# A change to a kernel

A Trainium2 kernel in Tile. Each change is traced through the code before it is run; then its result is given, and at the end why.

## The inputs

From the reference program:

~~~python
D_MODEL = 1024
BATCH = 1
SEQ = 1024
DEPTH = 1
GRID_W = 64
CTX_LEN = 256
RET_HEADS = 8
RET_QK_DIM = 64
RET_V_DIM = 128
RET_QK_WIDTH = RET_HEADS * RET_QK_DIM
RET_V_WIDTH = RET_HEADS * RET_V_DIM
CHUNK = 128
ROPE_BASE = 10000.0
FOURIER_GROUPS = 4
FOURIER_GROUP_DIM = 128
FOURIER_WIDTH = FOURIER_GROUPS * FOURIER_GROUP_DIM
Q_OFF = 0
K_OFF = Q_OFF + RET_QK_WIDTH
V_OFF = K_OFF + RET_QK_WIDTH
G_OFF = V_OFF + RET_V_WIDTH
F_OFF = G_OFF + RET_V_WIDTH
IN_COLS = F_OFF + FOURIER_WIDTH
N_BRANCHES = 2
FFN_DIM = 2816
CONV_W = 3
N_MOD = 6
EPS = 1e-6
kernel_name = "hybrid_retention_fourier_convffn_dit_block"
_drawn_inputs = setup_inputs
def setup_inputs(seed: int = 0) -> dict:
    key = jax.random.key(seed)
    ks = jax.random.split(key, 24)
    def nrm(k, shape, scale):
        return jax.random.normal(k, shape, jnp.float32) * scale
    d = D_MODEL
    base_decay = jnp.log(-jnp.log1p(-(2.0 ** (-5.0 - jnp.arange(RET_HEADS, dtype=jnp.float32)))))
    return {
        "x": nrm(ks[0], (BATCH, SEQ, d), 1.0),
        "c": nrm(ks[1], (BATCH, d), 1.0),
        "ctx": nrm(ks[2], (BATCH, CTX_LEN, d), 1.0),
        "c_ctx": nrm(ks[3], (d,), 1.0),
        "w_mod": nrm(ks[4], (DEPTH, d, N_MOD * d), 0.5 * d ** -0.5),
        "b_mod": nrm(ks[5], (DEPTH, N_MOD * d), 0.01),
        "norm1_w": 1.0 + nrm(ks[6], (DEPTH, d), 0.05),
        "w_in": nrm(ks[7], (DEPTH, d, IN_COLS), d ** -0.5),
        "ret_decay_f": base_decay[None] + nrm(ks[8], (DEPTH, RET_HEADS), 0.1),
        "ret_decay_b": base_decay[None] + nrm(ks[9], (DEPTH, RET_HEADS), 0.1),
        "w_ret_out": nrm(ks[10], (DEPTH, RET_V_WIDTH, d), RET_V_WIDTH ** -0.5),
        "w_four_out": nrm(ks[11], (DEPTH, FOURIER_WIDTH, d), FOURIER_WIDTH ** -0.5),
        "w_branch_gate": nrm(ks[12], (DEPTH, d, N_BRANCHES * d), d ** -0.5),
        "b_branch_gate": nrm(ks[13], (DEPTH, N_BRANCHES * d), 0.01),
        "w_out": nrm(ks[14], (DEPTH, d, d), d ** -0.5),
        "norm2_w": 1.0 + nrm(ks[15], (DEPTH, d), 0.05),
        "w_up": nrm(ks[16], (DEPTH, d, 2 * FFN_DIM), d ** -0.5),
        "conv_w": nrm(ks[17], (DEPTH, CONV_W, 2 * FFN_DIM), CONV_W ** -0.5),
        "conv_b": nrm(ks[18], (DEPTH, 2 * FFN_DIM), 0.01),
        "w_down": nrm(ks[19], (DEPTH, FFN_DIM, d), FFN_DIM ** -0.5),
        "final_norm_w": 1.0 + nrm(ks[20], (d,), 0.05),
    }
def setup_inputs(seed=0):
    import zlib
    import numpy as np
    out = dict(_drawn_inputs(seed))
    spreads = {}
    factors = {'b_mod': 4.894, 'norm1_w': 4.289, 'b_branch_gate': 33.104, 'norm2_w': 3.36, 'conv_b': 8.0}
    for name, (base, spread) in spreads.items():
        noise = np.random.default_rng([zlib.crc32(name.encode()), seed]).standard_normal(out[name].shape)
        drawn = base * np.exp(spread * noise) if base else spread * noise
        out[name] = __import__('jax').numpy.asarray(drawn.astype(out[name].dtype))
    for name, factor in factors.items():
        out[name] = (out[name] * factor).astype(out[name].dtype)
    return out
~~~

## The kernel

This version passes the check below. Parts that the changes do not touch are left out, as marked.

~~~python
from contextlib import ExitStack
import concourse.bass as bass
import concourse.tile as tile
from concourse import mybir
from concourse.masks import make_identity
from concourse._compat import with_exitstack
F32 = mybir.dt.float32
F32R = mybir.dt.float32r
I32 = mybir.dt.int32
AF = mybir.ActivationFunctionType
ALU = mybir.AluOpType
PSUM = bass.MemoryType.PSUM
DRAM = bass.MemoryType.DRAM
P = 128
D = 1024
L = 1024
LC = 256
KD = D // P
NT = L // P
H = 8
QK = 64
FF = 2816
NF = FF // P
NH = NF // 2
EPS = 1e-6
GRID_W = 64
T4 = 17
ONACT = (1,1,0,0)
MODS = (2, 2, 2, 2)
ONPOOL = (3,5)
SPLIT_U = ((1, 0),)
LOG2E = 1.4426950408889634
MAGIC = 12582912.0
LN2_HI = -0.693359375
LN2_LO = 2.12194440e-4
EXP_C = [1.0, 0.5, 1.0 / 6, 1.0 / 24, 1.0 / 120, 1.0 / 720, 1.0 / 5040]
@with_exitstack
def tile_block(ctx: ExitStack, tc: tile.TileContext, a: dict, out: bass.AP):
    nc = tc.nc
    V, S, T, G = nc.vector, nc.scalar, nc.tensor, nc.gpsimd
    dma = nc.sync.dma_start
    def tt(out, in0, in1, op):
        V.tensor_tensor(out=out, in0=in0, in1=in1, op=op)
    def tsc(out, in0, s1, op0, s2=None, op1=None):
        if op1 is None:
            V.tensor_scalar(out=out, in0=in0, scalar1=s1, scalar2=None, op0=op0)
        else:
            V.tensor_scalar(out=out, in0=in0, scalar1=s1, scalar2=s2, op0=op0, op1=op1)
    def stt(out, in0, s, in1, op0, op1):
        V.scalar_tensor_tensor(out=out, in0=in0, scalar=s, in1=in1, op0=op0, op1=op1)
    ADD, SUB, MUL = ALU.add, ALU.subtract, ALU.mult
    const = ctx.enter_context(tc.tile_pool(name="const", bufs=1))
    wps = ctx.enter_context(ExitStack())
    wp = wps.enter_context(tc.tile_pool(name="wp", bufs=2, side="right"))
    ops = ctx.enter_context(ExitStack())
    ap = ops.enter_context(tc.tile_pool(name="ap", bufs=4))
    dr = ctx.enter_context(tc.tile_pool(name="dr", bufs=1, space=DRAM))
    ident = const.tile([P, P], F32, name="ident")
    make_identity(nc, ident)
    silrow = const.tile([P, D], F32, name="silrow")
    modc = const.tile([P, 4, KD], F32, name="modc")
    sel = const.tile([P, 2], F32, name="sel")
    bmodc = const.tile([P, 6, KD], F32, name="bmodc")
    norms = const.tile([P, 2, KD], F32, name="norms")
    a1 = const.tile([P, KD, 2], F32, name="a1")
    b1 = const.tile([P, KD, 2], F32, name="b1")
    a2 = const.tile([P, KD], F32, name="a2")
    b2 = modc[:, 2, :]
    bbg = const.tile([P, 16], F32, name="bbg")
    convw = const.tile([P, 2 * NF, 3], F32, name="convw")
    convb = const.tile([P, 2 * NF], F32, name="convb")
    mhalf = const.tile([P, 4], F32, name="mhalf")
    epsc = const.tile([P, 1], F32, name="epsc")
    ycx = silrow[:, :LC]
    ones = const.tile([P, 256], F32, name="ones")
    V.memset(mhalf, -0.5)
    V.memset(epsc, EPS)
    r_d = dr.tile([H, P, L], F32, name="r_d")
    sr_d = dr.tile([KD, P, L], F32, name="sr_d")
    t_d = dr.tile([KD, P, L], F32, name="t_d")
    g_d = [dr.tile([1, L], F32, name=f"g_d{i}") for i in range(2)]
    def split(hi, lo, src):
        S.copy(hi, src)
        tt(lo, src, hi.bitcast(F32), SUB)
    def wload(w, i, name, scale=None, pool=None):
        hi, lo = ((pool or wp).tile([P, 2048], F32R, tag=f"w{n}", name=f"{name}{i}{n}") for n in ("hi", "lo"))
        for s in range(2):
            raw = wp.tile([P, 1024], F32, tag="wraw", bufs=3, name=f"{name}{i}r{s}")
            dma(raw, w[i, s])
            if scale is not None:
                tt(raw, raw, scale, MUL)
            c = slice(s * 1024, s * 1024 + 1024)
            split(hi[:, c], lo[:, c], raw)
        return hi, lo
    def wload_k(w, i, name, k=KD, scale=None, pool=None):
        return view(wload(w, i, name, scale, pool), "p (k n) -> p k n", k=k)
    def mm3(o, l, r, first, last):
        T.matmul(o, l[0], r[0], start=first, stop=False)
        T.matmul(o, l[0], r[1], start=False, stop=False)
        T.matmul(o, l[1], r[0], start=False, stop=last)
    def view(w, rest, **kw):
        return tuple(t.rearrange(rest, **kw) for t in w)
    def pick(w, *idx):
        return tuple(t[idx] for t in w)
    ALL = slice(None)
    def blk(i, n=P):
        return slice(i * n, i * n + n)
    pst = ctx.enter_context(ExitStack())
    pr = [pst.enter_context(tc.tile_pool(name="pr0", bufs=2, space=PSUM))]
    kps = ctx.enter_context(ExitStack())
    kp = kps.enter_context(tc.tile_pool(name="kp", bufs=1, space=PSUM))
    rcount = [0]
    def mmt(name):
        return pm[0].tile([P, 1024], F32, tag="mm", name=name)
    halves = []
    def half():
        if not halves:
            for i in (0, 1):
                ps = rt(f"half{i}")
                halves.extend((ps[:, :256], ps[:, 256:]))
        halves.append(halves.pop(0))
        return halves[-1]
    pm = []
    def rt(name):
        rcount[0] += 1
        return pr[rcount[0] % len(pr)].tile([P, 512], F32, tag="r", name=name)
    def mod_cols(pool, sil, w, j):
        ps = half()
        for s in range(2):
            raw = pool.tile([P, 1024], F32, tag="mraw", bufs=8, name=f"m1_{j}r{s}")
            dma(raw, w[j, s])
            for q in range(4):
                T.matmul(ps[32 * q:32 * q + 32, :], sil[:, 4 * s + q, :], raw[:, blk(q, 256)],
                         start=(s == 0), stop=(s == 1), tile_position=(0, 32 * q))
        rows = pool.tile([P, 256], F32, tag="mrows", bufs=2, name=f"m1_{j}rows")
# ... lines 136 to 142 left out
    def mod_dot(i):
        raw = wp.tile([P, 1024], F32, tag="wraw", bufs=3, name=f"mt{i}")
        dma(raw, a["wmT"][i])
        q, j = divmod(i, KD)
        acc = const.tile([P, 2], F32, tag="modh", bufs=2, name=f"mh{i}")
        for h in range(2):
            c = blk(h, 512)
            V.scalar_tensor_tensor(out=raw[:, c], in0=raw[:, c], scalar=1.0, in1=silrow[:, c], op0=MUL, op1=MUL,
                                   accum_out=acc[:, h:h + 1])
        stt(modc[:, q, j:j + 1], acc[:, 0:1], acc[:, 1:2], bmodc[:, 2 + q, j:j + 1], ADD, ADD)
        if j == KD - 1:
            if q == 1:
                stt(a2, modc[:, 1, :], 1.0, norms[:, 1, :], ADD, MUL)
            elif q != 2:
                ps = rt(f"gt{q}")
                T.transpose(out=ps[0:KD, 0:P], in_=modc[:, q, :], identity=ident)
                row = const.tile([KD, P], F32, tag="grow", name=f"gr{q}")
                S.copy(row, ps[0:KD, 0:P])
                dma(g_d[q // 3].rearrange("a (k p) -> (a k) p", p=P), row)
    def t2(pool, name, n=512, dt=F32, tag="t2"):
        return pool.tile([P, 512], dt, tag=tag, bufs=T2[tag], name=name)[:, :n]
# ... lines 164 to 176 left out
    def rstd_bc(pool, slices, n, name, y=None):
# ... lines 178 to 186 left out
        if y is None:
            y = pool.tile([P, n], F32, name=f"y{name}")
# ... lines 189 to 196 left out
    def h_slice(src, y, hi, lo, k, col, on_act):
        m, b = a1[:, k, col:col + 1], b1[:, k, col:col + 1]
        if on_act:
            tt(src, src, y, MUL)
            S.activation(src, src, AF.Identity, bias=b, scale=m)
            split(hi, lo, src)
        else:
            stt(src, src, m, y, MUL, MUL)
            S.activation(hi, src, AF.Identity, bias=b)
            stt(lo, src, b, hi.bitcast(F32), ADD, SUB)
    hT = [tuple(ap.tile([P, KD, 512], F32R, tag="A", name=f"h{t}{n}") for n in "hl") for t in range(2)]
    T2 = {"t2": 5}
    with tc.tile_pool(name="sp", bufs=1) as sp:
        xh = [sp.tile([P, KD, 512], F32, name=f"xh{t}") for t in range(2)]
        ccs = sp.tile([P, KD, 2], F32, name="ccs")
        sil = sp.tile([P, KD, 32], F32, name="sil")
# ... lines 213 to 216 left out
        V.memset(ones[:, 128:256], 1.0 / 32)
        w0 = [None] * KD
        groups = [(g // 2, blk(g % 2, 256), (2 * g, 2 * g + 1)) for g in range(4)]
        def load_x(g):
            t, c, _ = groups[g]
            for q in range(2):
                dma(xh[t][:, blk(q, 4), c], a["xT"][2 * g + q].rearrange("p (k n) -> p k n", k=4))
        def x_slices(g):
            t, c, _ = groups[g]
            return [xh[t][:, k, c] for k in range(KD)]
        w0t = [tuple(wp.tile([P, 4, 512], F32R, tag=f"w{n}", name=f"w0{i}{n}") for n in ("hi", "lo")) for i in range(2)]
        def load_w0(q):
            raw = wp.tile([P, 1024], F32, tag="wraw", bufs=3, name=f"w0r{q}")
            dma(raw, a["w_qkv0"][q // 2, q % 2])
            raw = raw.rearrange("p (k n) -> p k n", k=2)
            for k in range(2):
                w0[2 * q + k] = pick(w0t[q // 2], ALL, 2 * (q % 2) + k)
            ks = slice(2 * (q % 2), 2 * (q % 2) + 2)
            split(w0t[q // 2][0][:, ks], w0t[q // 2][1][:, ks], raw)
        def k_step(k, n, ps):
            mm3(ps, pick(hT[n // 4], ALL, k, blk(n % 4)), w0[k], k == 0, k == KD - 1)
        def h_step(g, k):
            t, c, _ = groups[g]
            h_slice(xh[t][:, k, c], ys[g], hT[t][0][:, k, c], hT[t][1][:, k, c], k, 0, ONACT[g])
        def k_steps(g, k):
            for n in groups[g][2]:
                k_step(k, n, psk[n])
        def mod(k):
            if k < KD:
                mod_cols(sp, sil, a["wm1"], k)
                if k % 2 == 0:
                    load_w0(k // 2)
        def rms(g):
            c = groups[g][1]
            return rstd_bc(sp, x_slices(g), c.stop - c.start, f"x{g}")
        psk = [kp.tile([P, 512], F32, name=f"pk{n}") for n in range(6)]
# ... lines 253 to 277 left out
        for k in range(1, KD):
# ... lines 279 to 287 left out
            if k == 4:
                cs = [sp.tile([P, 4, 256], F32, tag="mraw", bufs=8, name=f"cs{i}") for i in range(2)]
# ... lines 290 to 305 left out
    with tc.tile_pool(name="rp", bufs=1) as rp:
        def t4(name, shape=(4, 256), dt=F32):
            return rp.tile([P, *shape], dt, tag="t4", bufs=T4, name=name)
# ... lines 309 to 311 left out
        s0_all = rp.tile([P, H, P], F32, name="s0_all")
        dec = rp.tile([P, 32], F32, name="dec")
        lg = rp.tile([P, 32], F32, name="lg")
        expc = rp.tile([P, 6], F32, name="expc")
        ropec = rp.tile([P, NT, 2, 32], F32, name="ropec")
        decm = rp.tile([P, 4, P], F32, name="decm")
        sm = rp.tile([P, 56], F32, name="sm")
        smx = rp.tile([P, 56], F32, name="smx")
# ... lines 320 to 323 left out
        def decay_tables(p):
            x = t2(rp, f"dx{p}", tag="t2b")
            tab = rp.tile([P, 4, P], F32, tag="tab", bufs=1, name=f"tab{p}")
            for i in range(2):
                h = 2 * p + i
                tsc(x[:, blk(i)], decm[:, 0, :], lg[:, h:h + 1], MUL)
                stt(x[:, blk(i)], decm[:, 1, :], lg[:, 8 + h:9 + h], x[:, blk(i)], MUL, ADD)
                tsc(x[:, blk(2 + i)], decm[:, 2 + i, :], lg[:, 24 + 2 * p + i:25 + 2 * p + i], MUL)
            expo(tab.rearrange("p a b -> p (a b)"), x, rp, 512, -3, 84.0)
            for i in range(2):
                stt(tab[:, i, :], ident, 0.125, tab[:, i, :], MUL, ADD)
            return tab
        def in_proj(wk, t, ps):
            for n in range(4):
                for k in range(KD):
                    mm3(ps[:, n, :], pick(hT[t], ALL, k, blk(n)), wk(k), k == 0, k == KD - 1)
# ... lines 340 to 353 left out
        def ctx_proj(wk, name):
            ps = rt(name).rearrange("p (n c) -> p n c", n=2)
            for n in range(2):
                for k in range(KD):
                    mm3(ps[:, n, :], pick(hc[k // 4], ALL, k % 4, blk(n)), wk(k), k == 0, k == KD - 1)
            return ps
# ... lines 360 to 374 left out
        def retention(p, qkr, vt, tab, sg):
# ... lines 376 to 412 left out
            for t in range(2):
# ... lines 414 to 418 left out
                for i in range(2):
# ... lines 420 to 428 left out
                    st = rp.tile([P, 4, 6], F32, tag="st", bufs=2, name=f"st{h}{t}")
                    mv = rp.tile([P, 4, 2], F32, tag="mv", bufs=2, name=f"mv{h}{t}")
                    rs = rp.tile([P, 4], F32, tag="rst", bufs=2, name=f"rst{h}{t}")
                    nm = rp.tile([P, 4], F32, tag="nm", bufs=2, name=f"nm{h}{t}")
# ... lines 433 to 448 left out
        def gate_proj(p, w):
            sg = []
            for i in range(2):
                ps = mmt(f"g{p}{i}")
                for t in range(2):
                    for k in range(KD):
                        mm3(ps[:, blk(t, 512)], pick(w, ALL, k, blk(i)), pick(hT[t], ALL, k), k == 0, k == KD - 1)
                sg.append(t4(f"sg{p}{i}", (L,)))
                S.activation(sg[i], ps, AF.Silu)
            return sg
        def qkv_tiles(p):
            return [t4(f"qkr{p}{t}") for t in range(2)], [t4(f"v{p}{t}") for t in range(2)]
# ... lines 461 to 469 left out
        pm.append(pst.enter_context(tc.tile_pool(name="pm", bufs=2, space=PSUM)))
        pr.append(pst.enter_context(tc.tile_pool(name="pr1", bufs=2, space=PSUM)))
# ... lines 472 to 494 left out
        def run_mods(n):
            for _ in range(min(n, len(mods))):
                mod_dot(mods.pop(0))
        retention(0, qkr, vt, tab, sg)
        for p in range(1, 4):
# ... lines 500 to 518 left out
        def gate(w, js, cs, ss, name):
            pss = [mmt(f"{name}{c}") for c in cs]
            for t in range(2):
                for j, ps in zip(js, pss):
                    for k in range(KD):
                        mm3(ps[:, blk(t, 512)], pick(w, ALL, k, blk(j)), pick(hT[t], ALL, k), k == 0, k == KD - 1)
            for c, ps, s in zip(cs, pss, ss):
                S.activation(s, ps, AF.Sigmoid, bias=bbg[:, c:c + 1])
# ... lines 527 to 533 left out
    with tc.tile_pool(name="zp", bufs=1) as zp, tc.tile_pool(name="fp", bufs=1) as fp:
        z = tuple(zp.tile([P, 4, L], F32R, name=f"z{n}") for n in "hl")
        fourc = zp.tile([P, 1664], F32, name="fourc")
        cdft = zp.tile([P, 129], F32, name="cdft")
        x64 = zp.tile([P, 5, 4], F32, name="x64")
        dma(fourc, a["fourc"])
        dma(cdft, a["cdft"])
        def spectra(g, ps, X):
            f = fp.tile([P, L], F32, tag="f", name=f"f{g}")
            S.copy(f, ps)
            eo = fp.tile([P, L], F32, tag="eo", name=f"eo{g}")
            F = fp.tile([P, L], F32, tag="F", name=f"F{g}")
            def fold(src, n, c):
                tt(F[:, c + 1:c + n], src[:, 1:n], src[:, 2 * n - 1:n:-1], SUB)
                tt(F[:, c + n:c + 2 * n - 1], src[:, 1:n], src[:, 2 * n - 1:n:-1], ADD)
                S.copy(F[:, c:c + 1], src[:, 0:1])
                S.copy(F[:, c + 2 * n - 1:c + 2 * n], src[:, n:n + 1])
# ... lines 551 to 561 left out
            C, SN = cdft[:, 0:65], cdft[:, 65:129]
# ... lines 563 to 577 left out
        OC, OS, DC, DS, DD, EC, ES = 0, 512, 1024, 1152, 1280, 1408, 1536
        def mirror(ks):
            for k0, step, n, c in ks:
                yield SUB, slice(k0, 512, step), slice(c, c + n)
                yield ADD, slice(L - k0, 512, -step), slice(c, c + n)
        def transform(pr_, X):
# ... lines 584 to 593 left out
            q = fp.tile([P, 512], F32, tag="q", bufs=1, name=f"q{pr_}")
            S.copy(q, pn)
            zf = fp.tile([P, L + 1], F32, tag="zf", bufs=1, name=f"zf{pr_}")
# ... lines 597 to 604 left out
        def nyquist():
            pc, pd = rt("n0"), rt("n1")
            for i in range(2):
                T.matmul(pc[0:4, 0:256], x64[:, i, :], fourc[:, OC + 256 * i:OC + 256 * i + 256],
                         start=(i == 0), stop=(i == 1))
            T.matmul(pc[0:4, 256:384], x64[:, 2, :], fourc[:, DC:DC + 128], start=True, stop=True)
            T.matmul(pc[0:4, 384:512], x64[:, 3, :], fourc[:, EC:EC + 128], start=True, stop=True)
            T.matmul(pd[0:4, 0:64], x64[0:64, 4, :], fourc[0:64, DD + 64:DD + 128], start=True, stop=True)
            zn = tuple(fp.tile([P, L], F32R, tag=t, name=f"zn{t}")[0:4] for t in ("eo", "F"))
            parts = [(k, pc[0:4, c]) for _, k, c in mirror(((1, 2, 256, 0), (2, 4, 128, 256)))]
            parts += [(k, pd[0:4, c]) for _, k, c in mirror(((4, 8, 64, 0),))]
            for k, ps in parts + [(slice(0, L, 8), pc[0:4, 384:512])]:
                split(zn[0][:, k], zn[1][:, k], ps)
            return zn
        def place(zn):
            for i in range(2):
                for g in range(4):
                    r = 64 * (g % 2)
                    dma(z[i][r:r + 1, 2 * (g // 2) + 1, :].bitcast(F32), zn[i][g:g + 1, :].bitcast(F32))
        for i in range(2):
            w = wload_k(a["w_f"], i, "wf")
            X = fp.tile([P, 9, P], F32, tag="X", name=f"X{i}")
            for j in range(2):
                ps = mmt(f"f{i}{j}")
                for t in range(2):
                    for k in range(KD):
                        mm3(ps[:, blk(t, 512)], pick(w, ALL, k, blk(j)), pick(hT[t], ALL, k), k == 0, k == KD - 1)
                spectra(2 * i + j, ps, X)
            if i == 1:
                zn = nyquist()
            transform(i, X)
        place(zn)
        wfo = None
        for i in range(4):
            w = wload_k(a["w_bg"], 4 + i, "wbf")
            if i % 2 == 0:
                wfo = wload_k(a["w_four"], i // 2, "wfo", 4, pool=zp)
            ss = [fp.tile([P, L], F32, tag="s", bufs=2, name=f"s{2 * i + j}") for j in range(2)]
            if i == 3:
                gate(w, (0, 1), (8 + 2 * i, 9 + 2 * i), ss, "gf")
            for j in range(2):
                m = 2 * i + j
                if not (i == 3):
                    gate(w, (j,), (8 + m,), (ss[j],), "gf")
                ps = mmt(f"fo{m}")
                for t in range(2):
                    for k in range(4):
                        mm3(ps[:, blk(t, 512)], pick(wfo, ALL, k, blk(m % 4)), pick(z, ALL, k, blk(t, 512)),
                            k == 0, k == 3)
                tt(ss[j], ss[j], ps, MUL)
                dma(t_d[m], ss[j])
                run_mods(MODS[3])
    pst.close()
    pr[:] = [ctx.enter_context(tc.tile_pool(name="px", bufs=8, space=PSUM, reuse_waits="tile"))]
    x2_d = [dr.tile([P, L], F32, name=f"x2_d{n}") for n in range(NT)]
    h_d = [dr.tile([P, L], F32, name=f"h_d{n}") for n in range(4)]
    p_d = [[dr.tile([P, 512], F32, name=f"p_d{q}_{j}") for j in range(NH)] for q in range(7)]
    bp = ops.enter_context(tc.tile_pool(name="bp", bufs=3, reuse_waits="tile"))
    def big(pool, name):
        return pool.tile([P, KD, 512], F32R, tag="A" if pool is ap else "B", name=name)
    def pair(pool, name):
        return pool.tile([P, 2, 4, 512], F32R, tag="A" if pool is ap else "B", name=name)
    def load_r(t):
        r = tuple(big(ap, f"r{t}{n}") for n in "hl")
        for q in range(4):
            raw = wp.tile([P, 1024], F32, tag="wraw", bufs=3, name=f"rraw{t}{q}")
            raw = raw.rearrange("p (h n) -> p h n", h=2)
            hs = slice(2 * q, 2 * q + 2)
            dma(raw, r_d[hs, :, blk(t, 512)].rearrange("h p n -> p h n"))
            split(r[0][:, hs, :], r[1][:, hs, :], raw)
        return r
    def sum_sq(junk, src, ss, i):
        S.activation(junk, src, AF.Square, accum_out=ss[:, i:i + 1])
    def rms_rstd(ss):
        tt(ss[:, 0:1], ss[:, 0:1], ss[:, 1:2], ADD)
        tsc(ss[:, 0:1], ss[:, 0:1], 1.0 / D, MUL, EPS, ADD)
        G.tensor_tensor(out=ss[:, 0:1], in0=ss[:, 0:1], in1=mhalf[:, 0:1], op=ALU.pow)
        return ss[:, 0:1]
    def ssq(name):
        return const.tile([P, 2], F32, tag="ssq", bufs=8, name=f"ssq{name}")
    hops = {}
    order = [j + NH * e for j in range(NH) for e in range(2)]
    wops = {}
    bank = {}
    def chain(ps, x, y, first):
        for k in range(4):
            for l, r in ((0, 0), (0, 1), (1, 0)):
                T.matmul(ps, x[:, l, k], y[:, r, k], start=(first and k == 0 and l + r == 0),
                         stop=(k == 3 and l == 1), skip_group_check=True)
    def wop(i, name, src):
        t = fw.tile([P, 2, 4, P], F32R, tag="op", bufs=8, name=f"w{name}{i}")
        split(t[:, 0], t[:, 1], src)
        wops[i, name] = t
    def up_load(i, s):
        raw = fw.tile([P, 2, 4, P], F32, tag="raw", bufs=3, name=f"u{i}r{s}")
        dma(raw.rearrange("p a k n -> p (a k n)"), a["w_up"][i, s])
        wops[i, s] = raw
    def up_prep0(i):
        up_load(i, 0)
        wop(i, "b11", wops[i, 0][:, 0])
        wop(i, "b21", wops[i, 0][:, 1])
    def up_first(i):
        bank[i, "x"], bank[i, "z"] = rt(f"x{i}"), rt(f"z{i}")
        chain(bank[i, "x"], wops[i, "b11"], hops["a11"], True)
        chain(bank[i, "z"], wops[i, "b21"], hops["a12"], True)
    with tc.tile_pool(name="mp", bufs=2, reuse_waits="tile") as mp:
        g1 = mp.tile([P, L], F32, tag="g1", bufs=1, name="g1")
        dma(g1, g_d[0].partition_broadcast(P))
        def xn(name, shape=(2, 512)):
            return mp.tile([P, *shape], F32, tag="xn", bufs=6, name=name)
        def wo_mm(ps, y, w, q, n):
            for k in range(4):
                mm3(ps, pick(y, ALL, 4 * q + k, blk(n)), pick(w, ALL, k), k + q == 0, k + q == 4)
        def wo_out(ps, d, i, ss):
            tt(ps, ps, g1[:, blk(i, 512)], MUL)
            tt(d, d, ps, ADD)
            sum_sq(ps, d, ss, i)
        xrs = {}
        def norm(t, n, acc, ss):
            dma(x2_d[4 * t + n], acc)
            xrs[t, n] = xn(f"xr{t}{n}", (L,))
            S.mul(xrs[t, n], acc, rms_rstd(ss))
        def hops_out(t, n):
            xr = xrs.pop((t, n))
            hv = xn(f"hv{t}{n}", (KD, P))
            for h in range(2):
                ps = rt(f"tr{t}{n}{h}")
                for k in range(4):
                    T.transpose(out=ps[:, blk(k)], in_=xr[:, blk(4 * h + k)], identity=ident)
                for k in range(4):
                    m, b = (v[:, 4 * h + k:4 * h + k + 1] for v in (a2, b2))
                    if k % 2:
                        tsc(hv[:, 4 * h + k], ps[:, blk(k)], m, MUL, b, ADD)
                    else:
                        S.activation(hv[:, 4 * h + k], ps[:, blk(k)], AF.Identity, bias=b, scale=m)
            def hop(name, src):
                split(hops[name][:, 0, :, blk(n)], hops[name][:, 1, :, blk(n)], src)
            lo, hi = hv[:, 0:4], hv[:, 4:8]
            if t == 0:
                dma(h_d[n].rearrange("p (k c) -> p k c", k=KD), hv)
                hop("a11", lo)
                hop("a12", hi)
            else:
                h1, s12 = xn(f"h1{n}", (KD, P)), xn(f"s12{n}", (2, 4, P))
                dma(h1, h_d[n].rearrange("p (k c) -> p k c", k=KD))
                s1, s2, s3, s4 = s12[:, 0], s12[:, 1], h1[:, 0:4], h1[:, 4:8]
                tt(s3, s3, lo, SUB)
                tt(s2, hi, s3, SUB)
                hop("s2", s2)
                tt(s1, lo, hi, ADD)
                hop("s1", s1)
                hop("s3", s3)
                tt(s4, s4, s2, SUB)
                hop("s4", s4)
                hop("a22", hi)
        r = load_r(0)
        for t in range(2):
            y = tuple(big(ap if t == 0 else bp, f"y{t}{n}") for n in "hl")
            for i in range(4):
                w = wload_k(a["w_ret"], i, f"wr{t}")
                sr, tf = xn(f"sr{t}{i}"), xn(f"tf{t}{i}")
                ms = slice(2 * i, 2 * i + 2)
                dma(sr, sr_d[ms, :, blk(t, 512)].rearrange("m p n -> p m n"))
                dma(tf, t_d[ms, :, blk(t, 512)].rearrange("m p n -> p m n"))
                for j in range(2):
                    ps = rt(f"re{t}{i}{j}")
                    for k in range(KD):
                        mm3(ps, pick(w, ALL, k, blk(j)), pick(r, ALL, k), k == 0, k == KD - 1)
                    tt(sr[:, j], sr[:, j], ps, MUL)
                    tt(sr[:, j], sr[:, j], tf[:, j], ADD)
                    split(y[0][:, 2 * i + j, :], y[1][:, 2 * i + j, :], sr[:, j])
                    if t == 1 and i < 2:
                        hops_out(0, 2 * i + j)
            acc = [mp.tile([P, L], F32, tag="acc", bufs=4, name=f"acc{4 * t + n}") for n in range(4)]
            for n in range(4):
                dma(acc[n], a["xn"][4 * t + n])
            sqs = [ssq(f"b{t}{n}") for n in range(4)]
            pns = [rt(f"wo{t}0{n}") for n in range(4)]
            for q in range(2):
                w = wload_k(a["w_out"], q, f"wo{t}", 4)
                for n in range(4):
                    wo_mm(pns[n], y, w, q, n)
            for n in range(4):
                wo_out(pns[n], acc[n][:, 0:512], 0, sqs[n])
            ws = [wload_k(a["w_out"], 2 + q, f"wo{t}", 4) for q in range(2)]
            if t == 0:
                r = load_r(1)
                hops["a11"], hops["a12"] = pair(ap, "a11"), pair(ap, "a12")
            else:
                wps.close()
                fw = ops.enter_context(tc.tile_pool(name="fw", bufs=1, side="right", reuse_waits="tile"))
                for n, pool in (("s2", bp), ("s1", ap), ("s3", ap), ("s4", bp), ("a22", bp)):
                    hops[n] = pair(pool, n)
            for n in range(4):
                ps = rt(f"wo{t}1{n}")
                for q in range(2):
                    wo_mm(ps, y, ws[q], q, n)
                wo_out(ps, acc[n][:, 512:], 1, sqs[n])
                norm(t, n, acc[n], sqs[n])
                if t == 1:
                    if n > 1:
                        up_prep0(order[n - 2])
                    if n > 0:
                        hops_out(t, n - 1)
        for i in order[:2]:
            up_first(i)
        hops_out(1, 3)
    with tc.tile_pool(name="ff", bufs=1, reuse_waits="tile") as ff:
        def t5(i, n):
            return ff.tile([P, 4, P], F32, tag="T", bufs=4, name=f"{n}_{i}")
        def up_prep(i):
            up_load(i, 1)
            (b11, b21), (b12, b22) = ((wops[i, s][:, 0], wops[i, s][:, 1]) for s in range(2))
            t1, t2_, t3, t4_ = (t5(i, f"t{q}") for q in range(1, 5))
            tt(t1, b12, b11, SUB)
            tt(t2_, b22, t1, SUB)
            wop(i, "t2", t2_)
            wop(i, "t1", t1)
            tt(t3, b22, b12, SUB)
            wop(i, "t3", t3)
            wop(i, "b22", b22)
            tt(t4_, b21, t2_, SUB)
            wop(i, "t4", t4_)
        def up_mm(i):
            x, z, y = bank[i, "x"], bank[i, "z"], rt(f"y{i}")
            ca, cv = (ff.tile([P, L], F32, tag="c", bufs=4, name=f"c{n}{i}") for n in "av")
            lo, hi = slice(0, 512), slice(512, 1024)
            S.copy(ca[:, lo], x)
            tt(ca[:, lo], ca[:, lo], z, ADD)
            chain(x, wops[i, "t2"], hops["s2"], False)
            S.copy(cv[:, lo], x)
            chain(y, wops[i, "t1"], hops["s1"], True)
            S.copy(cv[:, hi], y)
            chain(x, wops[i, "t3"], hops["s3"], False)
            tt(cv[:, hi], cv[:, hi], x, ADD)
            chain(y, wops[i, "b22"], hops["s4"], False)
            tt(cv[:, lo], cv[:, lo], y, ADD)
            chain(x, wops[i, "t4"], hops["a22"], False)
            S.copy(ca[:, hi], x)
            return ca, cv
        def conv(i, ca, cv):
            u = []
            for j, c in ((0, ca), (1, cv)):
                ch = i + NF * j
                tl = ff.tile([P, L], F32, tag="t", bufs=4, name=f"t{i}{j}")
                S.activation(tl, c, AF.Identity, bias=convb[:, ch:ch + 1], scale=convw[:, ch, 1:2])
                stt(tl[:, 1:], c[:, :-1], convw[:, ch, 0:1], tl[:, 1:], MUL, ADD)
                stt(tl[:, :-1], c[:, 1:], convw[:, ch, 2:3], tl[:, :-1], MUL, ADD)
                u.append(tl)
            S.activation(u[0], u[0], AF.Gelu_apprx_tanh)
            tt(u[0], u[0], u[1], MUL)
            return u[0]
        def sums(j, pa, pb):
            A11, A21, A12, A22 = pa[:, 0:512], pa[:, 512:], pb[:, 0:512], pb[:, 512:]
            G.dma_start(p_d[0][j], A11)
            G.dma_start(p_d[1][j], A12)
            G.dma_start(p_d[6][j], A22)
            s1, s2, s3 = (ff.tile([P, 512], F32, tag="s", bufs=2, name=f"s{q}_{j}") for q in range(1, 4))
            tt(s1, A21, A22, ADD)
            G.dma_start(p_d[3][j], s1)
            tt(s2, s1, A11, SUB)
            G.dma_start(p_d[2][j], s2)
            tt(s3, A11, A21, SUB)
            G.dma_start(p_d[4][j], s3)
            tt(A12, A12, s2, SUB)
            G.dma_start(p_d[5][j], A12)
        def down_first(k):
            raw = fw.tile([P, 2, 512], F32, tag="raw", bufs=3, name=f"d0raw{k}")
            dma(raw[:, 0], p_d[0][k])
            dma(raw[:, 1], a["w_down"][0, k])
            if k % 2 == 0:
                first.append(ap.tile([P, 2, 4, 512], F32R, tag="A", name=f"first{k}"))
            op = first[k // 2][:, k % 2]
            split(op[:, 0:2], op[:, 2:4], raw)
        first = []
        up_prep(order[0])
        for n, i in enumerate(order):
            cs = up_mm(i)
            if n + 1 < NF:
                if n > 0:
                    up_prep0(order[n + 1])
                    up_first(order[n + 1])
                up_prep(order[n + 1])
            else:
                for k in range(4):
                    down_first(k)
            p = conv(i, *cs)
            if n % 2 == 0:
                pa = p
            else:
                sums(n // 2, pa, p)
    ops.close()
    with tc.tile_pool(name="dp", bufs=1, reuse_waits="tile") as dp:
        def dop(tag, name, src):
            t = dp.tile([P, 2, 512], F32R, tag=tag, bufs=3, name=name)
            split(t[:, 0], t[:, 1], src)
            return t[:, 0], t[:, 1]
        def a_op(q, k):
            raw = dp.tile([P, 512], F32, tag="pr", bufs=6, name=f"pr{q}{k}")
            dma(raw, p_d[q][k])
            return dop("oa", f"oa{q}{k}", raw)
        def step(ps, x, y, first, ns):
            for n in ns:
                for l, r in ((0, 0), (0, 1), (1, 0)):
                    T.matmul(ps[n], x[l][:, blk(n)], y[r], start=(first and l + r == 0), stop=(l == 1),
                             skip_group_check=True)
        raws = {}
        def draw(n, k):
            raws[n, k] = dp.tile([P, 512], F32, tag=f"raw{n}_{k}", name=f"d{n}_{k}")
            dma(raws[n, k], a["w_down"][n, k])
        N4, K = range(4), range(NH)
        X = [rt(f"dx{n}") for n in N4]
        for k in K:
            if k < 4:
                op = first[k // 2][:, k % 2]
                step(X, (op[:, 0], op[:, 2]), (op[:, 1], op[:, 3]), k == 0, N4)
            else:
                ra = a_op(0, k)
                draw(0, k)
                step(X, ra, dop("ob", f"ob0{k}", raws[0, k]), False, N4)
        c = [[dp.tile([P, 512], F32, name=f"c{q}{n}") for n in N4] for q in range(3)]
        Y = [rt(f"dy{n}") for n in N4]
        for k in K:
            if k < 4:
                draw(0, k)
            draw(2, k)
            tt(raws[0, k], raws[2, k], raws[0, k], SUB)
            step(Y, a_op(3, k), dop("ob", f"ob3{k}", raws[0, k]), k == 0, N4)
            if k < 4:
                S.copy(c[0][k], X[k])
        for k in K:
            draw(3, k)
            tt(raws[0, k], raws[3, k], raws[0, k], SUB)
            step(X, a_op(2, k), dop("ob", f"ob2{k}", raws[0, k]), False, N4)
            if k < 4:
                S.copy(c[2][k], Y[k])
        for k in K:
            step(Y, a_op(5, k), dop("ob", f"ob5{k}", raws[3, k]), False, N4)
            tt(raws[2, k], raws[3, k], raws[2, k], SUB)
            if k < 4:
                S.copy(c[1][k], X[k])
        g2 = dp.tile([P, L], F32, name="g2")
        fnw = dp.tile([P, L], F32, name="fnw")
        dma(g2, g_d[1].partition_broadcast(P))
        dma(fnw, a["fnw"].partition_broadcast(P))
        for k in K:
            step(X, a_op(4, k), dop("ob", f"ob4{k}", raws[2, k]), False, N4)
            draw(1, k)
            tt(raws[0, k], raws[1, k], raws[0, k], SUB)
            if k < 4:
                tt(c[1][k], c[1][k], Y[k], ADD)
        x2s, ots, sss = {}, {}, {}
        def fin(n, q, h):
            if n not in x2s:
                x2s[n] = dp.tile([P, L], F32, tag="x2", bufs=4, name=f"x2_{n}")
                dma(x2s[n], x2_d[n])
                ots[n] = dp.tile([P, L], F32, tag="ot", bufs=4, name=f"ot{n}")
                sss[n] = ssq(f"f{n}")
            cs = blk(q, 512)
            tt(ots[n][:, cs], h, g2[:, cs], MUL)
            tt(x2s[n][:, cs], x2s[n][:, cs], ots[n][:, cs], ADD)
            sum_sq(ots[n][:, cs], x2s[n][:, cs], sss[n], q)
        def final(n):
            rs = rms_rstd(sss[n])
            for q in range(2):
                cs = blk(q, 512)
                stt(ots[n][:, cs], x2s[n][:, cs], rs, fnw[:, cs], MUL, MUL)
                dma(out[blk(n), cs], ots[n][:, cs])
        Z = [rt(f"dz{n}") for n in N4]
        for k in K:
            step(Z, a_op(1, k), dop("ob", f"ob1{k}", raws[1, k]), k == 0, N4)
            if k < 4:
                tt(c[2][k], c[2][k], X[k], ADD)
            elif k < 8:
                fin(k - 4, 1, c[1][k - 4])
        last = []
        for k in K:
            o = a_op(6, k), dop("ob", f"ob6{k}", raws[0, k])
            if k < NH - 3:
                step(X, *o, False, N4)
            else:
                last.append(o)
            if k < 4:
                tt(c[0][k], c[0][k], Z[k], ADD)
                fin(k, 0, c[0][k])
                final(k)
            elif k < 8:
                fin(k, 1, c[2][k - 4])
        for n in N4:
            for o in last:
                step(X, *o, False, (n,))
            fin(4 + n, 0, X[n])
            final(4 + n)
def _layouts(x, c, ctx, c_ctx, w_mod, b_mod, norm1_w, w_in, ret_decay_f, ret_decay_b, w_ret_out, w_four_out,
             w_branch_gate, b_branch_gate, w_out, norm2_w, w_up, conv_w, conv_b, w_down, final_norm_w):
    import numpy as np
    f32 = np.float32
    C = np.ascontiguousarray
    def cols(w, idx):
        kt = w.shape[0] // P
        s = w[:, idx].reshape(kt, P, len(idx)).transpose(1, 0, 2).reshape(P, 2, -1)
        return s.transpose(1, 0, 2)
    def chunks(w, groups):
        return C(np.stack([cols(w, g) for g in groups]))
    def rng(a, n):
        return np.arange(a, a + n)
    o = {}
    xs, cx = x[0], ctx[0]
    o["xT"] = C(xs.T.reshape(2, 4, P, 4, 256).transpose(3, 0, 2, 1, 4).reshape(8, P, 1024))
    o["xn"] = C(xs.reshape(NT, P, D))
    o["ctxT"] = C(cx.T.reshape(KD, P, LC).transpose(1, 0, 2))
    o["cc"] = C(np.stack([c[0], c_ctx], -1).reshape(KD, P, 2).transpose(1, 0, 2))
    wm, bm = w_mod[0], b_mod[0]
    pair = lambda i0, i1: [np.concatenate([rng(i0 * D + P * j, P), rng(i1 * D + P * j, P)]) for j in range(KD)]
    o["wm1"] = chunks(wm, pair(1, 0))
    o["wmT"] = C(wm.reshape(D, 6, KD, P)[:, [2, 4, 3, 5]].transpose(1, 2, 3, 0).reshape(4 * KD, P, D))
    o["crow"] = C(c[0:1])
    bs = bm.reshape(6, KD, P)
    o["bmodc"] = C(bs[[1, 0, 2, 4, 3, 5]].transpose(2, 0, 1))
    o["norms"] = C(np.stack([norm1_w[0], norm2_w[0]]).reshape(2, KD, P).transpose(2, 0, 1))
    o["fnw"] = C(final_norm_w[None])
    wi = w_in[0]
    ko, vo, go, fo = 512, 1024, 2048, 3072
    qk = [np.concatenate([rng(P * p, P), rng(ko + P * p, P)]) for p in range(4)]
    qkv0 = np.concatenate([qk[0], rng(vo, 256)])
    o["w_qkv0"] = C(np.stack([cols(wi[512 * i:512 * i + 512], qkv0) for i in range(2)]))
    o["w_qk"] = chunks(wi, qk[1:])
    o["w_v"] = chunks(wi, [rng(vo + 256 * p, 256) for p in range(4)])
    o["w_g"] = chunks(wi, [rng(go + 256 * p, 256) for p in range(4)])
    o["w_f"] = chunks(wi, [rng(fo + 256 * i, 256) for i in range(2)])
    o["w_kc"] = chunks(wi, [rng(ko + 256 * i, 256) for i in range(2)])
    o["w_bg"] = chunks(w_branch_gate[0], [rng(256 * i, 256) for i in range(8)])
    o["bbg"] = C(b_branch_gate[0].reshape(16, P).T)
    o["w_ret"] = chunks(w_ret_out[0], [rng(256 * i, 256) for i in range(4)])
    fr = np.arange(64)
    back = np.where(fr, 128 - fr, 64)
    four_rows = np.concatenate([P * (2 * q + g) + f for q in range(2) for f in (fr, back) for g in range(2)])
    o["w_four"] = chunks(w_four_out[0][four_rows], [rng(512 * i, 512) for i in range(2)])
    o["w_out"] = C(np.stack([cols(w_out[0][512 * q:512 * q + 512], rng(512 * i, 512)) for i in range(2) for q in range(2)]))
    o["w_up"] = C(w_up[0].reshape(2, 4, P, 2, NF, P).transpose(4, 3, 2, 0, 1, 5).reshape(NF, 2, P, 1024))
    o["w_down"] = C(w_down[0].reshape(2, NH, P, 2, 512).transpose(3, 0, 1, 2, 4).reshape(4, NH, P, 512))
    o["convw"] = C(conv_w[0].T.reshape(2 * NF, P, 3).transpose(1, 0, 2))
    o["convb"] = C(conv_b[0].reshape(2 * NF, P).T)
    df, db = ret_decay_f[0], ret_decay_b[0]
    dec = np.empty((P, 32), f32)
    dec[:, 0:8], dec[:, 8:16] = df, db
    dec[:64, 16:24], dec[64:, 16:24] = df, db
    for h in range(H):
        r = slice(64 * (h % 2), 64 * (h % 2) + 64)
        dec[r, 24 + 2 * (h // 2)], dec[r, 25 + 2 * (h // 2)] = df[h], db[h]
    o["dec"] = dec
    s = np.arange(P)
    l = np.arange(LC).reshape(2, P)
    o["expc"] = C(np.stack([127 - s, s, 255 - l[0], l[0], 255 - l[1], l[1]], -1).astype(f32))
    d = s[None, :] - s[:, None]
    one = np.ones((P, 1))
    o["decm"] = C(np.stack([np.maximum(d, 0), np.maximum(-d, 0), one * (s + 1), one * (128 - s)], 1).astype(f32))
    t = np.arange(L)
    inv = (f32(10000.0) ** (-np.arange(16, dtype=f32) / f32(16))).astype(f32)
    ang = np.concatenate([(t // GRID_W).astype(f32)[:, None] * inv, (t % GRID_W).astype(f32)[:, None] * inv], 1)
    cs = np.stack([np.cos(ang), np.sin(ang)], 1).astype(f32)
    o["ropec"] = C(cs.reshape(NT, P, 2, 32).transpose(1, 0, 2, 3))
    def dft(ll, kk, n, fn):
        return fn(2 * np.pi * ((ll[:, None] * kk[None, :]) % n) / n)
    sc = 1.0 / np.sqrt(1024.0 * 128.0)
    r = np.arange
    odd = lambda n: 2 * r(n) + 1
    oc, on = dft(r(256), odd(256), 1024, np.cos), dft(r(256) + 1, odd(256), 1024, np.sin)
    dd = np.zeros((P, P))
    dd[64:, :64], dd[:64, 64:] = dft(r(64) + 1, odd(64), 256, np.sin), dft(r(64), odd(64), 256, np.cos)
    four = [oc[:128], oc[128:], on[:128], on[128:], dft(s, odd(128), 512, np.cos), dft(s + 1, odd(128), 512, np.sin),
            dd, dft(s, s, 128, np.cos), -dft(s, s, 128, np.sin)]
    o["fourc"] = C((np.concatenate(four, 1) * sc).astype(f32))
    o["cdft"] = C(np.concatenate([dft(s, r(65), 128, np.cos), dft(s, r(64), 128, np.sin)], 1).astype(f32))
    sel = np.zeros((P, 2), f32)
    sel[0::32, 0] = 1
    sel[1::32, 1] = 1
    o["sel"] = sel
    return o
def kernel(**inputs):
    import numpy as np
    import concourse.bacc as bacc
    from concourse.bass_utils import run_bass_kernel_spmd
    arrays = _layouts(**{k: np.asarray(v) for k, v in inputs.items()})
    nc = bacc.Bacc("TRN2", target_bir_lowering=False, num_devices=1)
    aps = {n: nc.dram_tensor(n, v.shape, mybir.dt.from_np(v.dtype), kind="ExternalInput").ap()
           for n, v in arrays.items()}
    out = nc.dram_tensor("out", (L, D), F32, kind="ExternalOutput").ap()
    with tile.TileContext(nc, schedule_with_timeline_sim=True) as tc:
        tile_block(tc, aps, out)
    r = run_bass_kernel_spmd(nc, [arrays], core_ids=[0])
    return r.results[0]["out"].reshape(1, L, D)
~~~

## The check

Each version is built for the chip and then run in the instruction-level simulator with its race detector on. The run must end, and the outputs must be finite and agree with the reference within bounds. A version can fail by a data race, a semaphore race, a deadlock, NaN or inf, wrong values, a read of memory that it has not written, or a refusal by the build. The simulator fills memory that was never written with NaN and refuses most reads of bytes that still belong to an earlier tile. Tile gives a tile its slot at its first write; tiles of one tag take their slots in the order in which the code first writes them, while other ready work may be reordered; a deadlock over slots is found when the kernel is built. The race detector takes semaphore waits and drains, with what follows from them, as order. Queue order serves between TensorE's matmuls and transposes, except in the row-tile case below; on another engine it does not order a compute instruction's write after an earlier compute instruction's read, whatever the distance. It also counts as data races, when nothing orders them, two engines on one PSUM bank and 32-partition quadrant, reads included; two matmuls from different row tiles of one tiling mode into one bank and quadrant; and two Pool instructions in which different Q7 cores both read or both write the same 16 partitions, the cores being counted from each operand's start partition. A wait on an engine's compute instruction covers its earlier compute instructions. Most reads of SBUF or PSUM bytes last written under another tensor's name are refused, padding included.

## Change 1, to the kernel above

~~~diff
--- before.py
+++ after.py
@@ -802,11 +802,11 @@
                 wo_out(ps, acc[n][:, 512:], 1, sqs[n])
                 norm(t, n, acc[n], sqs[n])
                 if t == 1:
-                    if n > 1:
-                        up_prep0(order[n - 2])
+                    if n > 0:
+                        up_prep0(order[n - 1])
                     if n > 0:
                         hops_out(t, n - 1)
-        for i in order[:2]:
+        for i in order[:3]:
             up_first(i)
         hops_out(1, 3)
     with tc.tile_pool(name="ff", bufs=1, reuse_waits="tile") as ff:
@@ -881,7 +881,7 @@
         for n, i in enumerate(order):
             cs = up_mm(i)
             if n + 1 < NF:
-                if n > 0:
+                if n > 1:
                     up_prep0(order[n + 1])
                     up_first(order[n + 1])
                 up_prep(order[n + 1])
@@ -896,11 +896,11 @@
     ops.close()
     with tc.tile_pool(name="dp", bufs=1, reuse_waits="tile") as dp:
         def dop(tag, name, src):
-            t = dp.tile([P, 2, 512], F32R, tag=tag, bufs=3, name=name)
+            t = early.pop(tag, None) or dp.tile([P, 2, 512], F32R, tag=tag, bufs=3, name=name)
             split(t[:, 0], t[:, 1], src)
             return t[:, 0], t[:, 1]
         def a_op(q, k):
-            raw = dp.tile([P, 512], F32, tag="pr", bufs=6, name=f"pr{q}{k}")
+            raw = early.pop("pr", None) or dp.tile([P, 512], F32, tag="pr", bufs=6, name=f"pr{q}{k}")
             dma(raw, p_d[q][k])
             return dop("oa", f"oa{q}{k}", raw)
         def step(ps, x, y, first, ns):
@@ -908,11 +908,22 @@
                 for l, r in ((0, 0), (0, 1), (1, 0)):
                     T.matmul(ps[n], x[l][:, blk(n)], y[r], start=(first and l + r == 0), stop=(l == 1),
                              skip_group_check=True)
-        raws = {}
+        N4, K = range(4), range(NH)
+        raws, early = {}, {}
+        def alloc(*nk):
+            for n, k in nk:
+                raws[n, k] = dp.tile([P, 512], F32, name=f"d{n}_{k}")
         def draw(n, k):
-            raws[n, k] = dp.tile([P, 512], F32, tag=f"raw{n}_{k}", name=f"d{n}_{k}")
             dma(raws[n, k], a["w_down"][n, k])
-        N4, K = range(4), range(NH)
+        early["oa"] = dp.tile([P, 2, 512], F32R, tag="oa", bufs=3, name="oa04")
+        alloc((0, 4), (0, 5))
+        c = [[dp.tile([P, 512], F32, name=f"c{q}{n}") for n in N4] for q in range(3)]
+        alloc(*((3, k) for k in range(4)))
+        early["ob"] = dp.tile([P, 2, 512], F32R, tag="ob", bufs=3, name="ob04")
+        alloc((0, 6), (0, 7))
+        early["pr"] = dp.tile([P, 512], F32, tag="pr", bufs=6, name="pr04")
+        alloc(*((0, k) for k in (8, 9, 10, 0, 1, 2, 3)))
+        alloc(*((2, k) for k in K), *((3, k) for k in K if k > 3), *((1, k) for k in K))
         X = [rt(f"dx{n}") for n in N4]
         for k in K:
             if k < 4:
@@ -922,7 +933,6 @@
                 ra = a_op(0, k)
                 draw(0, k)
                 step(X, ra, dop("ob", f"ob0{k}", raws[0, k]), False, N4)
-        c = [[dp.tile([P, 512], F32, name=f"c{q}{n}") for n in N4] for q in range(3)]
         Y = [rt(f"dy{n}") for n in N4]
         for k in K:
             if k < 4:
~~~

### Trace

1. The hunks in order.
 - Hunk 1: the `up_prep0` calls in the `t == 1` loop now run for n = 1, 2, 3 with `order[n - 1]`, and `up_first` runs for `order[:3]`. It touches tag `raw` (bufs=3) and tag `op` (bufs=8) in pool `fw`, and the `px` banks (bufs=8).
 - Hunk 2: in the `ff` loop, `up_prep0`/`up_first` start at n > 1 instead of n > 0. Same tags and banks.
 - Hunk 3: `dop` and `a_op` may take a tile from the dict `early`, keyed by tag `oa`, `ob` or `pr`.
 - Hunk 4: `alloc` makes the `d{n}_{k}` tiles ahead of time; `draw` only does the DMA; `early` gets three tiles; `c` is created there.
 - Hunk 5: the old line for `c` goes.

2. Index coverage of hunks 1 and 2. `order` is 0, 11, 1, 12, 2, ... with 22 entries. Before the change, n = 2, 3 prepared blocks 0 and 11, and the `ff` loop prepared `order[n + 1]` for n = 1..20, which is positions 2..21. After it, n = 1, 2, 3 prepare 0, 11, 1, and the `ff` loop does positions 3..21 from n = 2..20. Each block gets `up_prep0` and `up_first` once, and `bank[i, "x"]`, `wops[i, "b11"]` exist before `up_mm(i)`. Indices are complete.

3. PSUM banks. Could three early `up_first` calls starve the 8 banks? They hold x0, z0, x11, z11, x1, z1: 6 banks. `hops_out(1, 3)` then takes two banks for `tr13h`, making 8. These two are read by `tsc` and `S.activation` and released with no dependence on a later bank. `up_mm(0)` asks for `y0` as the next tile and can have a transpose bank. After `up_mm(0)` its x, z and y are free. At n = 1, `up_mm(11)` needs y11, while x11, z11, x1, z1 are held: 5 with y11. At n = 2, `up_mm(1)` holds 3, then `up_first(12)` takes 2. Banks suffice.

4. Tag `op`, 8 slots. First writes run b11/b21 of block 0, of block 11, of block 1: 6 tiles. `up_prep(0)` writes t2, t1 (7 and 8), then t3, b22, t4 (9, 10, 11). Tiles 9 and 10 want the slots of b11 and b21 of block 0, which `up_first(0)` last reads. It needs only `hops["a11"]` and `hops["a12"]`, filled at t == 0. Tile 11 wants another slot: b11 of block 11, freed by `up_first(11)`, already in the code. No cycle among `op` tiles alone.

5. Tag `raw`, 3 slots. `raw = fw.tile([P, 2, 4, P], F32, tag="raw", bufs=3, ...)`, first written by `dma(raw..., a["w_up"][i, s])`. First writes in code order are now:
 - u0r0 at n = 1, slot A;
 - u11r0 at n = 2, slot B;
 - u1r0 at n = 3, slot C;
 - u0r1, from `up_prep(order[0])` → `up_load(i, 1)`, the fourth.

 The question is which of A, B, C is free for u0r1. A tile's slot goes back when all its accessors have run. Later readers of each first-half tile are in `up_prep`, through `(b11, b21), (b12, b22) = ((wops[i, s][:, 0], wops[i, s][:, 1]) for s in range(2))`. These are the raw tiles, since `wops[i, s] = raw`; they are not the `op` copies.
 - u0r0 is read by `tt(t1, b12, b11, SUB)` and by `tt(t4_, b21, t2_, SUB)` in `up_prep(0)`. Both depend on b12, which lives in u0r1: the first directly, the second through t1 and t2_.
 - u11r0 is read by the same lines in `up_prep(11)`, which follow u11r1. That is the fifth `raw` tile, first written after u0r1.
 - u1r0 is read in `up_prep(1)`, which needs u1r1, later still.

6. Can any reordering open it? Tiles of one tag are first written in code order, so u11r1 and u1r1 cannot go ahead of u0r1. Even without that order each would face the same three full slots. u0r1 waits for a release of u0r0, u11r0 or u1r0. u0r0 is released only after `tt(t1, ...)`, which reads what the u0r1 DMA writes. The cycle is u0r1 DMA → release of u0r0 → t1 subtract → u0r1 DMA. It depends on no timing.

7. A count against the old code. Before, u0r0 and u11r0 filled two slots and u0r1 took the third. `up_prep(0)` then freed u0r0 and u0r1; u11r1 took one of them, and after `up_prep(11)` u1r0 and u1r1 found room. At most two unfinished first halves existed when a second half was loaded. The change makes it three while `bufs=3` stays, so the old kernel's margin of one is gone. `reuse_waits="tile"` on `fw` only concerns how reuse waits; a fourth slot does not come from it.

8. The `dp` hunks, briefly. `early.pop("pr", None)` gives pr04 to the first `a_op(0, 4)`, and `dop("oa", ...)` takes `early["oa"]`; the next `dop("ob", ...)` takes `early["ob"]`. Each pops once and later calls make a fresh tile. Shapes match: [P, 512] F32 and [P, 2, 512] F32R. `early` is bound before any call.
 `alloc` covers (0, k) as 4, 5, 6, 7, 8, 9, 10, 0, 1, 2, 3; (3, 0..3) and (3, 4..10); (2, K); (1, K): 44 distinct tiles, each written by its `draw` before a read. `alloc` gives only `name`, as `c` does, whose twelve tiles live together. The total size is the same as before. These hunks open nothing seen here.

9. Weighing. One fault found: the slot cycle on tag `raw`, certain on every schedule, and met when the kernel is built, ahead of anything the simulator could report. The expected result is a deadlock found by the build at the first write of u0r1.

Verdict before the run: it deadlocks (chance of passing: 3 in 100).

### Result

The version deadlocked.

~~~text
DeadlockException: Deadlock detected!
Tile u0r1_7803 (needed by I-7804, InstDMACopy from kernel.py::700) is waiting for a slot of tag 'raw' of pool 'fw' (bufs=3); all of that tag's slots are held by u0r0_7485, u11r0_7563, u1r0_7641.
If the tiles on a line above must be live at the same time, raise bufs= for their tag or give some of them another tag.
  line 1103, in kernel: with tile.TileContext(nc, schedule_with_timeline_sim=True) as tc:
~~~

## Trying a fix

Step 5 found it: the message has u0r1 waiting for tag 'raw' (bufs=3) while u0r0, u11r0 and u1r0 hold it. A repair can supply a fourth slot. Tag `op` gives up one of its 8 equal 4 KiB slots, since the `mp` phase has almost no SBUF spare.

~~~diff
--- before.py
+++ after.py
@@ -693,9 +693,9 @@
                          stop=(k == 3 and l == 1), skip_group_check=True)
     def wop(i, name, src):
-        t = fw.tile([P, 2, 4, P], F32R, tag="op", bufs=8, name=f"w{name}{i}")
+        t = fw.tile([P, 2, 4, P], F32R, tag="op", bufs=7, name=f"w{name}{i}")
         split(t[:, 0], t[:, 1], src)
         wops[i, name] = t
     def up_load(i, s):
-        raw = fw.tile([P, 2, 4, P], F32, tag="raw", bufs=3, name=f"u{i}r{s}")
+        raw = fw.tile([P, 2, 4, P], F32, tag="raw", bufs=4, name=f"u{i}r{s}")
         dma(raw.rearrange("p a k n -> p (a k n)"), a["w_up"][i, s])
         wops[i, s] = raw
@@ -870,5 +870,5 @@
             G.dma_start(p_d[5][j], A12)
         def down_first(k):
-            raw = fw.tile([P, 2, 512], F32, tag="raw", bufs=3, name=f"d0raw{k}")
+            raw = fw.tile([P, 2, 512], F32, tag="raw", bufs=4, name=f"d0raw{k}")
             dma(raw[:, 0], p_d[0][k])
             dma(raw[:, 1], a["w_down"][0, k])
~~~

u0r1 takes the fourth slot, and `up_prep(0)` then frees two for u11r1. Pool `fw` stays at 11 slots of 4 KiB. Seven `op` slots hold the six early operands and t2 of block 0; t1 waits for b11 of block 0, whose reader `up_first(0)` comes earlier in the code. Later blocks need five operands at once, plus two that `up_first` frees. The remaining risk is a second fault in the `dp` hunks, which the build has not yet reached. Chance of passing: 85 in 100.

The patched version passed the check.

The run confirms the repair in the simulator; the patched version was not run on a chip. The patch cures the fault and keeps every line of the change. It gives up one `op` slot, so t1 of block 0 waits for an earlier operand's release. No run tested the space claim or the `op` hunk alone. Another place is the order: block 1's `up_prep0` and `up_first` could follow `up_prep(order[0])`, giving up that early start.

## Why change 1 failed

By the setup's rule a tile takes its slot at its first write, and tiles of one tag do so in code order. A wait therefore has an end only if some holder's last use does not depend on the waiting tile. Before the change just two first halves were loaded ahead of the first `up_prep`, so its second half had the third slot and completed the pair, whose release made room for the next one.

On a chip. The build stops while the instructions are being ordered, so no program exists and nothing reaches a chip.

The trace in hindsight. The forecast was right, and by the true cause. Steps 5 and 6 decided it.

Step 4 says `up_first(0)` "needs only `hops["a11"]` and `hops["a12"]`". It also reads `wops[i, "b11"]` and `wops[i, "b21"]`, and takes two banks; the finding is untouched. Its "filled at t == 0" holds only for the argument of `hops_out(0, 2 * i + j)`: those calls are made in the `t == 1` pass of the outer loop, while the `t == 0` pass only creates the two tiles.

Step 7 says "after `up_prep(11)` u1r0 and u1r1 found room". `up_prep(0)` freed two slots and u11r1 took one, so there was room for u1r0 before `up_prep(11)` ended; only u1r1 had to wait for it.

The patched version's pass, which keeps three early blocks, supports the closings on banks and on the `dp` hunks. It supports that on tag `op` too, with one slot fewer than step 4 counted. No step rested on left-out lines.

To carry over. When a change prepares one more block ahead, count the tiles of each tag that a later step will still read, and check that the tile which this later step loads first still finds a slot under `bufs`.
